# A change to a kernel

A Trainium2 kernel in Tile for eight cores. Each change is traced through the code before it is run; then its result is given, and at the end why.

## The inputs

From the reference program:

~~~python
D_MODEL = 1024
BATCH = 1
SEQ = 256
DEPTH = 1
MEM_LEN = 256
POOL_WINDOWS = (2, 4, 8, 16)
N_POOL_GROUPS = 4
D_POOL = D_MODEL
POOL_GROUP = D_POOL // N_POOL_GROUPS
D_LRU = D_MODEL
N_LRU_HEADS = 4
LRU_BLOCK = D_LRU // N_LRU_HEADS
CONV_WIDTH = 4
RG_C = 8.0
N_XATTN_HEADS = 4
XATTN_HEAD_DIM = D_MODEL // N_XATTN_HEADS
N_EXPERTS = 32
TOP_K = 4
D_EXPERT = D_MODEL
SWIGLU_LIMIT = 7.0
SWIGLU_ALPHA = 1.702
EXPERT_BLOCK = 256
RMS_EPS = 1e-6
OFF_POOL = 0
OFF_LRU_X = OFF_POOL + D_POOL
OFF_LRU_Y = OFF_LRU_X + D_LRU
OFF_GATE_A = OFF_LRU_Y + D_LRU
OFF_GATE_B = OFF_GATE_A + D_MODEL
D_IN_TOTAL = OFF_GATE_B + D_MODEL
kernel_name = "hybrid_pool_rglru_xattn_moe"
~~~

The reference program's inputs, by name, type and shape, before any split over the cores:

~~~text
x: bfloat16 [1, 256, 1024]
mem: bfloat16 [1, 256, 1024]
norm_mix: bfloat16 [1, 1024]
w_in: bfloat16 [1, 1024, 5120]
w_pool_group: bfloat16 [1, 4, 256, 256]
pool_scale: bfloat16 [1, 1024]
w_pool_proj: bfloat16 [1, 1024, 1024]
conv_w: bfloat16 [1, 4, 1024]
conv_b: bfloat16 [1, 1024]
lru_w_a: bfloat16 [1, 4, 256, 256]
lru_b_a: bfloat16 [1, 1024]
lru_w_x: bfloat16 [1, 4, 256, 256]
lru_b_x: bfloat16 [1, 1024]
lru_lambda: bfloat16 [1, 1024]
w_lru_proj: bfloat16 [1, 1024, 1024]
w_mix_out: bfloat16 [1, 1024, 1024]
norm_xattn: bfloat16 [1, 1024]
norm_mem: bfloat16 [1, 1024]
w_q: bfloat16 [1, 1024, 1024]
w_kv: bfloat16 [1, 1024, 2048]
w_o: bfloat16 [1, 1024, 1024]
norm_moe: bfloat16 [1, 1024]
w_router: bfloat16 [1, 1024, 32]
b_router: bfloat16 [1, 32]
w_gate_up: bfloat16 [1, 32, 1024, 2048]
b_gate_up: bfloat16 [1, 32, 2048]
w_down: bfloat16 [1, 32, 1024, 1024]
b_down: bfloat16 [1, 32, 1024]
norm_final: bfloat16 [1024]
~~~

## The kernel

This version passes the check below.

~~~python
import numpy as np
import ml_dtypes
import concourse.bass as bass
from concourse import mybir
from concourse.mybir import AluOpType as ALU, ActivationFunctionType as AF, AxisListType as AX
BF = mybir.dt.bfloat16
F16 = mybir.dt.float16
F32 = mybir.dt.float32
C8 = ("core_a", "core_b", "hbm")
C4 = ("core_a", "core_b")
GROUPS = [list(range(8))]
CAP = 64
RING = 33
def input_shard_spec():
    return {
        "w_pool_group": (None, C4, None, "hbm"),
        "lru_w_a": (None, C4, None, "hbm"),
        "lru_w_x": (None, C4, None, "hbm"),
        "pool_scale": (None, C8),
        "lru_b_a": (None, C8),
        "lru_b_x": (None, C8),
        "lru_lambda": (None, C8),
        "conv_w": (None, None, C4),
        "conv_b": (None, C4),
        "w_pool_proj": (None, None, C8),
        "w_lru_proj": (None, None, C8),
        "w_mix_out": (None, None, C8),
        "w_o": (None, None, C8),
        "w_q": (None, None, C4),
        "w_router": (None, C8, None),
        "w_gate_up": (None, C8, None, None),
        "b_gate_up": (None, C8, None),
        "w_down": (None, C8, None, None),
        "b_down": (None, C8, None),
    }
def _pool_matrices():
    t = np.arange(256)
    out = np.zeros((4, 256, 256), np.float32)
    for gi, w in enumerate((2, 4, 8, 16)):
        d = t[None, :] - t[:, None]
        out[gi] = ((d >= 0) & (d < w)) / np.minimum(t + 1, w)[None, :] - np.eye(256)
    return out
def kernel(tc, ins, outs):
    nc = tc.nc
    bf = ml_dtypes.bfloat16
    eye = np.eye(128, dtype=np.float32)
    early = np.concatenate([eye.astype(bf).view(np.uint16), eye.astype(np.float16).view(np.uint16)], 1)
    c_early = nc.inline_tensor(np.ascontiguousarray(early).view(np.float32), name="c_early")
    tri = (np.arange(128)[:, None] < np.arange(128)[None, :]).astype(np.float16)
    iot = np.broadcast_to(np.arange(128) % CAP - 1000.0, (128, 128)).astype(np.float16)
    f16s = np.ascontiguousarray(np.concatenate([tri, iot], 1)).view(np.float32)
    blk = (np.arange(128)[:, None] // 4 == np.arange(128)[None, :] // 4).astype(np.float32)
    c_late = nc.inline_tensor(np.ascontiguousarray(np.concatenate([eye, blk, f16s], 1)), name="c_late")
    c_pool = nc.inline_tensor(_pool_matrices().astype(np.float16), name="c_pool")
    V, S, P, T = nc.vector, nc.scalar, nc.gpsimd, nc.tensor
    pid_sp = nc.sync.partition_id()
    pid_pl = nc.gpsimd.partition_id()
    pid_v = nc.vector.partition_id()
    pid_s = nc.scalar.partition_id()
    stream = []
    def sdma(out, in_, lag=3):
        d = nc.sync.dma_start(out=out, in_=in_)
        if len(stream) >= lag:
            tc.add_manual_dep(
                d.ins,
                stream[-lag].ins.name,
                mybir.DependencyInfo(mybir.DependencyClass.Sync, mybir.DependencyReason.DATA),
                reason="throttle",
            )
        stream.append(d)
        return d
    def mm(out, lhsT, rhs, start, stop, skip=False):
        return T.matmul(out, lhsT=lhsT, rhs=rhs, start=start, stop=stop, skip_group_check=skip)
    def gather(name, dst, src, pat="R p f -> S p R f", sizes=None):
        with tc.collective(replica_groups=GROUPS, shared_outs=[dst], sems=1, stream=name) as cc:
            inc = cc.remote_dma_broadcast_einops(dst, src, remote_sem=cc.sems[0], repeat=pat, sizes=sizes)
            cc.wait_inc(cc.sems[0], inc, acquire=[dst])
    with (
        tc.sbuf_pool(name="const", bufs=1) as cp,
        tc.sbuf_pool(name="ring", bufs=RING) as ring,
        tc.sbuf_pool(name="act", bufs=1) as ap,
    ):
        def wt(name):
            return ring.tile([128, 2048], BF, name=name, tag="w")
        x_sb = wt("x_sb")[:].rearrange("p (t d) -> p t d", t=2)
        xv = ins["x"][0].rearrange("(t p) d -> p t d", t=2)
        for t in range(2):
            sdma(x_sb[:, t, :], xv[:, t, :])
        ce = cp.tile([128, 128], F32, name="ce")
        S.dma_start(out=ce[:], in_=c_early[:])
        ones16 = cp.tile([128, 512], F16, name="ones16")
        V.memset(ones16[:], 1.0)
        eps = cp.tile([128, 2], F32, name="eps")
        V.memset(eps[:], 1e-6)
        identb = ce[:, 0:64].bitcast(BF)
        ident16 = ce[:, 64:128].bitcast(F16)
        va = cp.tile([22, 128], BF, name="va")
        vb = cp.tile([25, 128], BF, name="vb")
        def rows8(t):
            return t[0, :].rearrange("(k p) -> k p", p=128)
        S.dma_start(out=va[0:8, :], in_=rows8(ins["norm_mix"]))
        S.dma_start(out=va[8:16, :], in_=ins["conv_w"][0].rearrange("w (k p) -> (w k) p", p=128))
        S.dma_start(out=va[16:18, :], in_=ins["conv_b"][0, :].rearrange("(k p) -> k p", p=128))
        for i, n in enumerate(("lru_b_a", "lru_b_x", "lru_lambda", "pool_scale")):
            P.dma_start(out=va[18 + i:19 + i, :], in_=ins[n][:, :])
        pm = cp.tile([128, 2, 256], F16, name="pm")
        P.dma_start(out=pm[:], in_=c_pool[bass.ds(pid_pl // 2, 1)].rearrange("o (t p) n -> p (o t) n", p=128))
        P.dma_start(out=vb[0:8, :], in_=rows8(ins["norm_mem"]))
        P.dma_start(out=vb[8:16, :], in_=rows8(ins["norm_xattn"]))
        P.dma_start(out=vb[16:24, :], in_=rows8(ins["norm_moe"]))
        P.dma_start(out=vb[24:25, :], in_=ins["norm_moe"][:, bass.ds(pid_pl * 128, 128)])
        cl = cp.tile([128, 384], F32, name="cl")
        P.dma_start(out=cl[:], in_=c_late[:])
        ident32 = cl[:, 0:128]
        blk32 = cl[:, 128:256]
        tri16 = cl[:, 256:320].bitcast(F16)
        iota = cl[:, 320:384].bitcast(F16)
        w_r = cp.tile([128, 32], BF, name="w_r")
        P.dma_start(out=w_r[:], in_=ins["w_router"][0])
        br = cp.tile([128, 32], BF, name="br")
        P.dma_start(out=br[:], in_=ins["b_router"][0, :].partition_broadcast(128))
        bgu = cp.tile([128, 128], BF, name="bgu")
        V.memset(bgu[64:128, :], 0.0)
        P.dma_start(out=bgu[0:64, :], in_=ins["b_gate_up"][0].rearrange("e (r p) -> (e r) p", p=128))
        bdn = cp.tile([4, 1024], BF, name="bdn")
        P.dma_start(out=bdn[:], in_=ins["b_down"][0])
        gfin = cp.tile([128, 256], BF, name="gfin")
        P.dma_start(
            out=gfin[:],
            in_=ins["norm_final"][:].rearrange("(q n) -> q n", q=4).unsqueeze(0).to_broadcast([32, 4, 256]),
        )
        onesb = cp.tile([128, 1], BF, name="onesb")
        V.memset(onesb[:], 1.0)
        mhalf = cp.tile([128, 2], F32, name="mhalf")
        V.memset(mhalf[:], -0.5)
        msg5 = cp.tile([128, 2, 97], F32, name="msg5")
        wi = ins["w_in"][0].rearrange("(k p) c -> p k c", p=128)
        def k8(ap_, w):
            return ap_.rearrange("p (k c) -> p k c", c=w)
        t_ = wt("w_lx")
        w_lx = k8(t_[:], 256)
        sdma(w_lx, wi[:, :, bass.ds(1024 + (pid_sp // 2) * 256, 256)])
        t_ = wt("w_misc")
        w_a, w_x, w_pg = (k8(t_[:, 1024 + i * 256:1280 + i * 256], 128) for i in range(3))
        x_own = k8(t_[:, 1792:2048], 128)
        w_ge = k8(t_[:, 0:1024], 128)
        sdma(w_a, ins["lru_w_a"][0, 0].rearrange("(k p) c -> p k c", p=128), lag=4)
        sdma(w_x, ins["lru_w_x"][0, 0].rearrange("(k p) c -> p k c", p=128), lag=4)
        sdma(w_ge, wi[:, :, bass.ds(2048 + pid_sp * 128, 128)], lag=4)
        t_ = wt("w_pl")
        w_pl = k8(t_[:], 256)
        sdma(w_pl, wi[:, :, bass.ds((pid_sp // 2) * 256, 256)], lag=4)
        sdma(w_pg, ins["w_pool_group"][0, 0].rearrange("(k p) c -> p k c", p=128), lag=4)
        sdma(x_own, xv[:, :, bass.ds(pid_sp * 128, 128)], lag=4)
        m_sb = wt("m_sb")[:].rearrange("p (t d) -> p t d", t=2)
        sdma(m_sb, ins["mem"][0].rearrange("(t p) d -> p t d", t=2))
        def own_cols(dst, name):
            sdma(dst, ins[name][0].rearrange("(k p) c -> p k c", p=128))
        def own_rows8(dst, name):
            sdma(dst, ins[name][0].rearrange("(p k) c -> p k c", k=8))
        t_ = wt("w_gab")
        w_ga, w_gb = k8(t_[:, 0:1024], 128), k8(t_[:, 1024:2048], 128)
        sdma(w_ga, wi[:, :, bass.ds(3072 + pid_sp * 128, 128)])
        sdma(w_gb, wi[:, :, bass.ds(4096 + pid_sp * 128, 128)])
        t_ = wt("w_ppl")
        w_pp, w_lp = k8(t_[:, 0:1024], 128), k8(t_[:, 1024:2048], 128)
        own_rows8(w_pp, "w_pool_proj")
        own_rows8(w_lp, "w_lru_proj")
        wkv = ins["w_kv"][0].rearrange("(k p) c -> p k c", p=128)
        w_k = k8(wt("w_k")[:], 256)
        sdma(w_k, wkv[:, :, bass.ds((pid_sp // 2) * 256, 256)])
        w_v = k8(wt("w_v")[:], 256)
        sdma(w_v, wkv[:, :, bass.ds(1024 + (pid_sp // 2) * 256, 256)])
        w_q = k8(wt("w_q")[:], 256)
        own_cols(w_q, "w_q")
        t_ = wt("w_moo")
        w_mo, w_oo = k8(t_[:, 0:1024], 128), k8(t_[:, 1024:2048], 128)
        own_rows8(w_mo, "w_mix_out")
        own_cols(w_oo, "w_o")
        wgu_t, wdn_t = [], []
        for e in range(4):
            for k in range(8):
                t = wt("wgu%d_%d" % (e, k))
                sdma(t[:], ins["w_gate_up"][0, e, k * 128:(k + 1) * 128, :])
                wgu_t.append(t)
            for k in range(4):
                t = wt("wdn%d_%d" % (e, k))
                td = t[:].rearrange("p (j n) -> p j n", j=2)
                sdma(td, ins["w_down"][0, e, k * 256:(k + 1) * 256, :].rearrange("(j p) n -> p j n", p=128))
                wdn_t.append(td)
        man = tc.manual_schedule(engines={mybir.EngineType.PE, mybir.EngineType.Activation, mybir.EngineType.DVE})
        man.__enter__()
        warm = cp.tile([128, 2], F32, name="warm")
        S.activation(warm[:, 0:1], eps[:, 0:1], AF.Sqrt)
        na = [0]
        def a1(name, dt=F32, shape=(128, 256)):
            na[0] += 1
            return ap.tile(list(shape), dt, name=name, tag="A1", bufs=7)
        def rstd_of(ss, n, name):
            ms = cp.tile([128, n], F32, name=name + "_ms")
            P.tensor_scalar(ms[:], ss, 1e-6, None, ALU.add)
            rs = cp.tile([128, n], F32, name=name + "_rs")
            P.tensor_tensor(rs[:], ms[:], mhalf[:, 0:n], ALU.pow)
            return rs
        def rsqrt_act(ss, p0, p1, n, name):
            sd = cp.tile([128, n], F32, name=name + "_sd")
            S.activation(sd[p0:p1, :], ss, AF.Sqrt, bias=eps[p0:p1, 0:1])
            rs = cp.tile([128, n], F32, name=name + "_rs")
            V.reciprocal(rs[p0:p1, :], sd[p0:p1, :])
            return rs
        with tc.psum_pool(name="ps", bufs=1) as ps:
            def bank(tag, shape, dt=F32, name=None):
                bufs = {"tr": 2, "mm": 4, "sm": 2}[tag]
                return ps.tile(shape, dt, name=name or tag, tag=tag, bufs=bufs)
            def spin(n, name):
                wz = bank("sm", [128, 512], name=name)
                for i in range(n):
                    mm(wz[:], ones16[:, 0:128], ones16[:], True, True)
            veca = cp.tile([128, 22], F32, name="veca")
            vecb = cp.tile([128, 25], F32, name="vecb")
            def vc(i):
                return veca[:, i:i + 1]
            spin(14, "warm0")
            vps = bank("tr", [128, 22], BF)
            T.transpose(vps[:], va[:], identb[0:22, 0:22])
            def sumsq(src, t, ss, name, eng):
                junk = ap.tile([128, 1024], BF, name=name + "_junk%d" % t, tag="T2", bufs=6)
                if eng is S:
                    S.activation(junk[:], src[:, t, :], AF.Square, scale=1.0 / 32, accum_out=ss[:, t:t + 1])
                else:
                    V.scalar_tensor_tensor(junk[:], src[:, t, :], 1.0 / 1024, src[:, t, :], ALU.mult, ALU.mult, accum_out=ss[:, t:t + 1])
            def norm_rest(src, ss, gv, name):
                rs = rsqrt_act(ss[:], 0, 128, 2, name)
                dg = ap.tile([128, 2, 128], F16, name=name + "_dg", tag="dg")
                for t in range(2):
                    V.tensor_scalar(dg[:, t, :], ident16, rs[:, t:t + 1], None, ALU.mult)
                hT = ap.tile([128, 8, 256], F16, name=name + "_T", tag=name + "_T")
                for k2 in range(4):
                    pt = bank("tr", [128, 2, 256])
                    for kk in range(2):
                        k = k2 * 2 + kk
                        for t in range(2):
                            mm(pt[:, kk, t * 128:(t + 1) * 128], src[:, t, k * 128:(k + 1) * 128], dg[:, t, :], True, True)
                    for kk in range(2):
                        k = k2 * 2 + kk
                        if kk == 0:
                            V.tensor_scalar(hT[:, k, :], pt[:, kk, :], gv[:, k:k + 1], None, ALU.mult)
                        else:
                            S.activation(hT[:, k, :], pt[:, kk, :], AF.Copy, scale=gv[:, k:k + 1])
                return hT
            x_ss = cp.tile([128, 2], F32, name="x_ss")
            sumsq(x_sb, 0, x_ss, "x", S)
            sumsq(x_sb, 1, x_ss, "x", V)
            V.tensor_copy(veca[:], vps[:])
            hT = norm_rest(x_sb, x_ss, veca, "x")
            def z_tile(w, c0, name):
                z = bank("mm", [128, 256], F32, name=name)
                for k in range(8):
                    mm(z[:], w[:, k, c0:c0 + 128], hT[:, k, :], k == 0, k == 7)
                return z
            lam = vc(20)
            sc8 = cp.tile([128, 10], F32, name="sc8")
            S.activation(sc8[:, 0:1], lam, AF.Abs)
            S.activation(sc8[:, 1:2], sc8[:, 0:1], AF.Exp, scale=-1.0)
            V.tensor_scalar(sc8[:, 2:3], sc8[:, 1:2], 1.0, None, ALU.add)
            S.activation(sc8[:, 3:4], sc8[:, 2:3], AF.Ln)
            V.tensor_scalar(sc8[:, 4:5], lam, 0.0, None, ALU.min)
            V.tensor_sub(sc8[:, 5:6], sc8[:, 4:5], sc8[:, 3:4])
            ls4 = sc8[:, 6:7]
            ls8 = sc8[:, 7:8]
            V.tensor_scalar(ls4, sc8[:, 5:6], 4.0, None, ALU.mult)
            V.tensor_scalar(ls8, sc8[:, 5:6], 8.0, None, ALU.mult)
            bh = cp.tile([128, 2], F32, name="bh")
            V.tensor_scalar(bh[:], veca[:, 18:20], 0.5, None, ALU.mult)
            xr = ap.tile([128, 2, 256], F32, name="xr", tag="T2", bufs=6)
            xr16 = ap.tile([128, 2, 256], F16, name="xr16")
            for i in range(2):
                z = z_tile(w_lx, i * 128, "zl")
                S.activation(xr[:, i, :], z[:], AF.Identity, scale=vc(14 + i), bias=vc(16 + i))
                for w in (2, 1):
                    s = 3 - w
                    V.scalar_tensor_tensor(xr[:, i, s:], z[:, 0:256 - s], vc(8 + 2 * w + i), xr[:, i, s:], ALU.mult, ALU.add)
                V.tensor_copy(xr16[:, i, 0:3], xr[:, i, 0:3])
                V.scalar_tensor_tensor(xr16[:, i, 3:], z[:, 0:253], vc(8 + i), xr[:, i, 3:], ALU.mult, ALU.add)
            upt = ap.tile([128, 2, 256], F16, name="upt")
            for t in range(2):
                z = bank("mm", [128, 256], F32, name="zp")
                for k in range(8):
                    mm(z[:], hT[:, k, t * 128:(t + 1) * 128], w_pl[:, k, :], k == 0, k == 7)
                S.activation(upt[:, t, :], z[:], AF.Copy)
            zg = z_tile(w_ge, 0, "zg")
            gs_ = a1("gs_")
            S.activation(gs_[:], zg[:], AF.Square, scale=0.044715 ** 0.5)
            gt_ = a1("gt_")
            V.scalar_tensor_tensor(gt_[:], gs_[:], 1.0, zg[:], ALU.add, ALU.mult)
            tr_ = a1("tr_")
            ti_ = a1("ti_")
            for w, o, b in ((w_a, tr_, 0), (w_x, ti_, 1)):
                z = bank("mm", [128, 256], F32, name="zab")
                for k in range(2):
                    mm(z[:], w[:, k, :], xr16[:, k, :], k == 0, k == 1)
                S.activation(o[:], z[:], AF.Tanh, scale=0.5, bias=bh[:, b:b + 1])
            a2_ = a1("a2_")
            S.activation(a2_[:], tr_[:], AF.Exp, scale=ls8, bias=ls8)
            a_ = a1("a_")
            S.activation(a_[:], tr_[:], AF.Exp, scale=ls4, bias=ls4)
            gh_ = a1("gh_")
            S.activation(gh_[:], gt_[:], AF.Tanh, scale=0.7978845608028654)
            V.tensor_scalar(a2_[:], a2_[:], 1.0, None, ALU.min)
            mu = a1("mu")
            V.memset(mu[:, 0:1], 1.0)
            S.activation(mu[:, 1:], a2_[:, 1:], AF.Sqrt, scale=-1.0, bias=1.0)
            pT = ap.tile([128, 2, 256], F16, name="pT")
            for c in range(2):
                z = bank("mm", [128, 256], F32, name="zq")
                for t in range(2):
                    mm(z[:], upt[:, t, c * 128:(c + 1) * 128], pm[:, t, :], t == 0, t == 1)
                S.activation(pT[:, c, :], z[:], AF.Copy)
            ix = a1("ix")
            V.scalar_tensor_tensor(
                ix[:], ti_[:], 1.0, xr16[:].rearrange("p k n -> p (k n)")[:, bass.ds((pid_v % 2) * 256, 256)], ALU.add, ALU.mult
            )
            gl = ap.tile([128, 256], F32, name="gl")
            V.scalar_tensor_tensor(gl[:], gh_[:], 1.0, zg[:], ALU.add, ALU.mult)
            b_ = a1("b_")
            V.scalar_tensor_tensor(b_[:], mu[:], 0.5, ix[:], ALU.mult, ALU.mult)
            hs = a1("hs")
            V.tensor_tensor_scan(hs[:], a_[:], b_[:], 0.0, ALU.mult, ALU.add)
            ms2 = ap.tile([128, 256], F16, name="ms2")
            V.scalar_tensor_tensor(ms2[:], hs[:], 0.5, gl[:], ALU.mult, ALU.mult)
            z = bank("mm", [128, 256], F32, name="zr")
            for c in range(2):
                mm(z[:], w_pg[:, c, :], pT[:, c, :], c == 0, c == 1)
            ms1 = ap.tile([128, 256], F16, name="ms1")
            S.activation(ms1[:], z[:], AF.Copy, scale=vc(21))
            SC = "R (a k) f -> S (R a) k f"
            G1a = ap.tile([128, 8, 256], F16, name="G1a", tag="GA")
            gather("e1a", G1a[:], ms1[:], SC, dict(k=8))
            G1b = ap.tile([128, 8, 256], F16, name="G1b", tag="GB")
            gather("e1b", G1b[:], ms2[:], SC, dict(k=8))
            vps = bank("sm", [128, 25], BF)
            T.transpose(vps[:], vb[:], identb[0:25, 0:25])
            V.tensor_copy(vecb[:], vps[:])
            xT = ap.tile([128, 256], F32, name="xT")
            pt = bank("sm", [128, 256], BF)
            for t in range(2):
                T.transpose(pt[:, t * 128:(t + 1) * 128], x_own[:, t, :], identb)
            V.tensor_copy(xT[:], pt[:])
            m_ss = cp.tile([128, 2], F32, name="m_ss")
            sumsq(m_sb, 0, m_ss, "mem", S)
            sumsq(m_sb, 1, m_ss, "mem", V)
            ta = ap.tile([128, 256], F32, name="ta")
            tb = ap.tile([128, 256], F32, name="tb")
            zga = z_tile(w_ga, 0, "zgate")
            zgb = z_tile(w_gb, 0, "zgate")
            memT = norm_rest(m_sb, m_ss, vecb, "mem")
            S.activation(ta[:], zga[:], AF.Tanh, scale=0.5)
            S.activation(tb[:], zgb[:], AF.Tanh, scale=0.5)
            ya = bank("mm", [128, 256], F32, name="ya")
            for c in range(8):
                mm(ya[:], w_pp[:, c, :], G1a[:, c, :], c == 0, c == 7)
            V.scalar_tensor_tensor(ta[:], ta[:], 1.0, ya[:], ALU.add, ALU.mult)
            yb = bank("mm", [128, 256], F32, name="yb")
            for c in range(8):
                mm(yb[:], w_lp[:, c, :], G1b[:, c, :], c == 0, c == 7)
            V.scalar_tensor_tensor(tb[:], tb[:], 1.0, yb[:], ALU.add, ALU.mult)
            mT = ap.tile([128, 256], F16, name="mT")
            V.tensor_add(mT[:], ta[:], tb[:])
            G2 = ap.tile([128, 8, 256], F16, name="G2", tag="x_T")
            gather("e2", G2[:], mT[:], SC, dict(k=8))
            kT = ap.tile([128, 2, 256], F32, name="kT", tag="T2", bufs=6)
            for c in range(2):
                z = bank("mm", [128, 256], F32, name="zk")
                for k in range(8):
                    mm(z[:], w_k[:, k, c * 128:(c + 1) * 128], memT[:, k, :], k == 0, k == 7)
                S.activation(kT[:, c, :], z[:], AF.Copy)
            vv = ap.tile([128, 2, 256], F16, name="vv")
            for t in range(2):
                z = bank("mm", [128, 256], F32, name="zv")
                for k in range(8):
                    mm(z[:], memT[:, k, t * 128:(t + 1) * 128], w_v[:, k, :], k == 0, k == 7)
                S.activation(vv[:, t, :], z[:], AF.Copy)
            wqg = ap.tile([128, 8, 256], F16, name="wqg", tag="GQ")
            for k in range(8):
                V.tensor_scalar(wqg[:, k, :], w_q[:, k, :], vecb[:, 8 + k:9 + k], None, ALU.mult)
            wrg = cp.tile([128, 32], F32, name="wrg")
            V.tensor_scalar(wrg[:], w_r[:], vecb[:, 24:25], None, ALU.mult)
            bps = bank("sm", [128, 64], BF)
            T.transpose(bps[:], bgu[0:64, :], identb[0:64, 0:64])
            bguT = cp.tile([128, 64], F32, name="bguT")
            V.tensor_copy(bguT[:], bps[:])
            z = bank("mm", [128, 256], F32, name="zmo")
            for c in range(8):
                mm(z[:], w_mo[:, c, :], G2[:, c, :], c == 0, c == 7)
            x1h = ap.tile([128, 2, 128], F16, name="x1h")
            x1o = ap.tile([128, 2, 128], F32, name="x1o")
            def tp(t):
                return t[:].rearrange("d (s t p) -> d t s p", s=8, t=2)
            def sp(t):
                return t[:].rearrange("d t (s p) -> d t s p", s=8)
            for dst in (x1h, x1o):
                for t in range(2):
                    V.scalar_tensor_tensor(sp(dst)[:, t], tp(z)[:, t], 0.5, tp(xT)[:, t], ALU.mult, ALU.add)
            G3 = ap.tile([128, 8, 256], F16, name="G3", tag="GB")
            gather("e3", G3[:], x1h[:].rearrange("p t n -> p (t n)"))
            zt = [bank("sm", [128, 128], F32, name="zt%d" % t) for t in range(2)]
            for t in range(2):
                mm(zt[t][:], x1o[:, t, :], ident32, True, False)
            xs = ap.tile([128, 8, 128], F16, name="xs", tag="T2", bufs=6)
            V.tensor_copy(xs[:], G3[:, :, bass.ds((pid_v % 2) * 128, 128)])
            sq = ap.tile([128, 8, 128], BF, name="sq", tag="T2", bufs=6)
            S.activation(sq[:], G3[:, :, bass.ds((pid_s % 2) * 128, 128)], AF.Square, scale=1.0 / 32)
            qT = ap.tile([128, 2, 128], F32, name="qT")
            for c in range(2):
                z = bank("mm", [128, 256], F32, name="zq")
                for k in range(8):
                    mm(z[:, 0:128], wqg[:, k, c * 128:(c + 1) * 128], xs[:, k, :], k == 0, k == 7)
                V.tensor_scalar(qT[:, c, :], z[:, 0:128], 1.0 / 16, None, ALU.mult)
            zs = bank("tr", [128, 64])
            for k in range(8):
                mm(zs[:, 0:1], sq[:, k, :], onesb[:], k == 0, k == 7)
            ssq = cp.tile([128, 1], F32, name="ssq")
            V.tensor_copy(ssq[:], zs[:, 0:1])
            rq = rstd_of(ssq[:], 1, "rq")
            sps = bank("mm", [128, 256], F32, name="sps")
            for c in range(2):
                mm(sps[:], qT[:, c, :], kT[:, c, :], c == 0, c == 1)
            mx = cp.tile([128, 1], F32, name="mx")
            V.reduce_max(mx[:], sps[:], AX.X)
            nb = cp.tile([128, 1], F32, name="nb")
            V.tensor_scalar(nb[:], mx[:], rq[:], -1.0, ALU.mult, ALU.mult)
            pr = ap.tile([128, 256], F16, name="pr")
            psm = cp.tile([128, 1], F32, name="psm")
            S.activation(pr[:], sps[:], AF.Exp, scale=rq[:], bias=nb[:], accum_out=psm[:])
            rp = cp.tile([128, 1], F32, name="rp")
            V.reciprocal(rp[:], psm[:])
            dgp = ap.tile([128, 128], F16, name="dgp")
            V.tensor_scalar(dgp[:], ident16, rp[:], None, ALU.mult)
            prT = ap.tile([128, 256], F16, name="prT")
            pt = bank("tr", [128, 256], F32)
            for t in range(2):
                mm(pt[:, t * 128:(t + 1) * 128], pr[:, t * 128:(t + 1) * 128], dgp[:], True, True)
            V.tensor_copy(prT[:, 0:128], pt[:, 0:128])
            S.activation(prT[:, 128:256], pt[:, 128:256], AF.Copy)
            oT = ap.tile([128, 256], F16, name="oT")
            z = bank("mm", [128, 256], F32, name="zo")
            for c in range(2):
                for t in range(2):
                    mm(z[:, c * 128:(c + 1) * 128], vv[:, t, c * 128:(c + 1) * 128], prT[:, t * 128:(t + 1) * 128], t == 0, t == 1)
            V.tensor_copy(oT[:, 0:128], z[:, 0:128])
            S.activation(oT[:, 128:256], z[:, 128:256], AF.Copy)
            S.activation(warm[:, 1:2], eps[:, 0:1], AF.Sqrt)
            G4 = ap.tile([128, 8, 256], F16, name="G4", tag="GA")
            gather("e4", G4[:], oT[:])
            wz = bank("mm", [128, 512], name="warm1")
            for i in range(8):
                mm(wz[:], ones16[:, 0:128], ones16[:], True, True)
            g4 = G4[:].rearrange("p (h t) (c n) -> p h c t n", t=2, c=2)
            z = bank("mm", [128, 2, 128], F32, name="zx2")
            for h in range(4):
                for c in range(2):
                    mm(z[:], w_oo[:, h * 2 + c, :], g4[:, h, c], h == 0 and c == 0, h == 3 and c == 1)
            for t in range(2):
                for h in range(4):
                    for c in range(2):
                        mm(zt[t][:], g4[:, h, c, t, :], w_oo[:, h * 2 + c, :], False, h == 3 and c == 1)
            x2T = ap.tile([128, 2, 128], F32, name="x2T")
            V.tensor_add(x2T[:], z[:], x1o[:])
            zl = bank("tr", [128, 2, 32])
            for t in range(2):
                mm(zl[:, t, :], x2T[:, t, :], wrg[:], True, True)
            x2h = msg5[:].rearrange("p t n -> p (t n)").bitcast(F16).rearrange("p (t n) -> p t n", t=2)
            jq = ap.tile([128, 128], BF, name="jq")
            for t in range(2):
                S.activation(jq[:], zt[t][:], AF.Square, scale=1.0 / 32, accum_out=msg5[:, t, 96:97])
                V.tensor_copy(x2h[:, t, 0:128], zt[t][:])
            V.tensor_copy(msg5[:, :, 64:96], zl[:])
            G5 = ap.tile([128, 8, 194], F32, name="G5", tag="GQ")
            g5h = G5[:].rearrange("p r n -> p (r n)").bitcast(F16).rearrange("p (r n) -> p r n", r=8)
            gather("e5", G5[:], msg5[:].rearrange("p t n -> p (t n)"))
            xpad = ap.tile([128, 2, 1024], F16, name="xpad", tag="x_T")
            P.memset(xpad[:], 0.0)
            V.tensor_copy(xpad[:, :, bass.ds(pid_v * 128, 128)], x2h[:, :, 0:128])
        with tc.psum_pool(name="ps2", bufs=1, reuse_waits="tile") as ps2:
            def gu(name, shape=(128, 8, CAP), dt=F32):
                return ps2.tile(list(shape), dt, name=name, tag="gu", bufs=3)
            def ypt(name, shape, dt=F32):
                return ps2.tile(list(shape), dt, name=name, tag="yp")
            acc = [ps2.tile([128, 2, 512], F32, name="acc%d" % t, tag="acc%d" % t) for t in range(2)]
            for t in range(2):
                for n in range(2):
                    mm(acc[t][:, n, :], ident16, xpad[:, t, n * 512:(n + 1) * 512], True, False)
            wz = ypt("warm2", [128, 512])
            for i in range(8):
                mm(wz[:], ones16[:, 0:128], ones16[:], True, True)
            lsum = cp.tile([128, 2, 33], F32, name="lsum")
            g5f = G5[:].rearrange("p r (t n) -> p t n r", t=2)
            V.reduce_sum(lsum[:, :, 32:33], g5f[:, :, 96:97, :], AX.X)
            r2sd = cp.tile([128, 2], F32, name="r2sd")
            S.activation(r2sd[:], lsum[:, :, 32], AF.Sqrt, bias=eps[:, 0:1])
            V.reduce_sum(lsum[:, :, 0:32], g5f[:, :, 64:96, :], AX.X)
            r2 = cp.tile([128, 2], F32, name="r2")
            V.reciprocal(r2[:], r2sd[:])
            lg = cp.tile([128, 2, 32], F32, name="lg")
            m8 = cp.tile([128, 2, 8], F32, name="m8")
            mk16 = cp.tile([128, 2, 4], F16, name="mk16")
            for t in range(2):
                V.scalar_tensor_tensor(lg[:, t, :], lsum[:, t, 0:32], r2[:, t:t + 1], br[:], ALU.mult, ALU.add)
            for t in range(2):
                V.max(m8[:, t, :], lg[:, t, :])
            for t in range(2):
                V.tensor_scalar(mk16[:, t, :], lg[:, t, bass.ds(pid_v * 4, 4)], m8[:, t, 3:4], None, ALU.is_ge)
            pz = ypt("pz", [128, 2, 4])
            mm(pz[:, 0, :], tri16, mk16[:, 0, :], True, True)
            mm(pz[:, 1, :], tri16, mk16[:, 1, :], True, False)
            mm(pz[:, 1, :], ones16[:, 0:128], mk16[:, 0, :], False, True)
            pos = cp.tile([128, 2, 4], F32, name="pos")
            V.scalar_tensor_tensor(pos[:], mk16[:], -1000.0, pz[:], ALU.mult, ALU.add)
            Pm = ap.tile([128, 2, 4, CAP], F16, name="Pm")
            for t in range(2):
                for e in range(4):
                    V.tensor_scalar(Pm[:, t, e, :], iota[:, 0:CAP], pos[:, t, e:e + 1], r2[:, t:t + 1], ALU.is_equal, ALU.mult)
            xg = ap.tile([128, 8, 4 * CAP], F16, name="xg", tag="mem_T")
            for d2 in range(4):
                z = gu("zxg%d" % d2, (128, 2, 256))
                for dd in range(2):
                    d = d2 * 2 + dd
                    for t in range(2):
                        mm(z[:, dd, :], g5h[:, d, t * 194:t * 194 + 128], Pm[:, t, :, :].rearrange("p e s -> p (e s)"), t == 0, t == 1)
                V.tensor_scalar(xg[:, 2 * d2, :], z[:, 0, :], vecb[:, 16 + 2 * d2:17 + 2 * d2], None, ALU.mult)
                S.activation(xg[:, 2 * d2 + 1, :], z[:, 1, :], AF.Copy, scale=vecb[:, 17 + 2 * d2:18 + 2 * d2])
            gps, ups, has, yps = {}, {}, {}, {}
            def bias(e, h):
                pst = gu("g%d_%d" % (h, e))
                (ups if h else gps)[e] = pst
                r0 = e * 16 + h * 8
                S.activation(pst[:], bguT[:, r0:r0 + 8].unsqueeze(2).to_broadcast([128, 8, CAP]), AF.Copy)
            def guk(e, h, k):
                pst = (ups if h else gps)[e]
                w = wgu_t[e * 8 + k]
                for f in range(8):
                    c0 = h * 1024 + f * 128
                    mm(pst[:, f, :], w[:, c0:c0 + 128], xg[:, k, e * CAP:(e + 1) * CAP], False, k == 7, skip=True)
            def act_g(e):
                g_ = ap.tile([128, 512], F32, name="g_", tag="T2", bufs=6)
                V.tensor_scalar(g_[:], gps[e][:].rearrange("p f s -> p (f s)"), 7.0, None, ALU.min)
                th = ap.tile([128, 512], F32, name="th", tag="T2", bufs=6)
                S.activation(th[:], g_[:], AF.Tanh, scale=0.851)
                return g_, th
            def act_u(e, g_, th):
                u_ = ap.tile([128, 512], F32, name="u_", tag="T2", bufs=6)
                V.tensor_scalar(u_[:], ups[e][:].rearrange("p f s -> p (f s)"), 7.0, -7.0, ALU.min, ALU.max)
                V.scalar_tensor_tensor(u_[:], u_[:], 1.0, g_[:], ALU.add, ALU.mult)
                ha = ap.tile([128, 8, CAP], F16, name="ha", tag="ha", bufs=2)
                V.scalar_tensor_tensor(ha[:].rearrange("p f s -> p (f s)"), th[:], 1.0, u_[:], ALU.add, ALU.mult)
                has[e] = ha
            def down(e):
                yp = ypt("yp", [128, 512])
                for f in range(8):
                    w = wdn_t[e * 4 + f // 2]
                    for n in range(2):
                        mm(yp[n * 64:(n + 1) * 64, :], has[e][:, f, :], w[:, f % 2, n * 512:(n + 1) * 512], f == 0, f == 7)
                yps[e] = yp
            def ycopy(e):
                ys = ap.tile([128, 512], BF, name="ys", tag="ys", bufs=2)
                V.tensor_copy(ys[:, 0:256], yps[e][:, 0:256])
                S.activation(ys[:, 256:512], yps[e][:, 256:512], AF.Copy)
                yps[e] = ys
            def combine(e):
                for t in range(2):
                    for n in range(2):
                        mm(acc[t][:, n, :], gmT[n * 64:(n + 1) * 64, e, t, :], yps[e][n * 64:(n + 1) * 64, :], False, e == 3)
            bias(0, 0)
            bias(0, 1)
            for k in range(8):
                guk(0, 0, k)
                guk(0, 1, k)
            nm = cp.tile([128, 2], F32, name="nm")
            V.tensor_scalar(nm[:], m8[:, :, 0], -1.0, None, ALU.mult)
            gt = cp.tile([128, 2, 32], F32, name="gt")
            gs = cp.tile([128, 2], F32, name="gs")
            for t in range(2):
                S.activation(gt[:, t, :], lg[:, t, :], AF.Exp, bias=nm[:, t:t + 1])
                V.scalar_tensor_tensor(gt[:, t, :], lg[:, t, :], m8[:, t, 3:4], gt[:, t, :], ALU.is_ge, ALU.mult)
            V.reduce_sum(gs[:], gt[:], AX.X)
            rg = cp.tile([128, 2], F32, name="rg")
            V.reciprocal(rg[:], gs[:])
            go = cp.tile([128, 2, 4], F32, name="go")
            for t in range(2):
                V.tensor_scalar(go[:, t, :], gt[:, t, bass.ds(pid_v * 4, 4)], rg[:, t:t + 1], None, ALU.mult)
            goh = cp.tile([128, 2, 4], F32, name="goh")
            V.tensor_scalar(goh[:], go[:], 0.5, None, ALU.mult)
            go16 = cp.tile([128, 2, 4], BF, name="go16")
            V.tensor_copy(go16[:], go[:])
            Gm = ap.tile([128, 2, 4, 2 * CAP], BF, name="Gm", tag="T2", bufs=6)
            for t in range(2):
                for e in range(4):
                    V.tensor_scalar(Gm[:, t, e, :], iota, pos[:, t, e:e + 1], goh[:, t, e:e + 1], ALU.is_equal, ALU.mult)
            bias(1, 0)
            g0 = act_g(0)
            act_u(0, *g0)
            bias(1, 1)
            bias(2, 0)
            for k in range(8):
                guk(1, 0, k)
            gmT = ap.tile([128, 4, 2, 128], BF, name="gmT")
            pt = ypt("gmp", [128, 4, 2, 128], BF)
            for e in range(4):
                for t in range(2):
                    T.transpose(pt[:, e, t, :], Gm[:, t, e, :], identb)
            V.tensor_copy(gmT[:, 0:2], pt[:, 0:2])
            V.tensor_copy(gmT[:, 2:4], pt[:, 2:4])
            goT = cp.tile([4, 2, 128], BF, name="goT")
            for k in range(8):
                guk(1, 1, k)
            pt = ypt("gop", [128, 2, 128], BF)
            for t in range(2):
                T.transpose(pt[0:4, t, :], go16[:, t, :], identb)
            V.tensor_copy(goT[:], pt[0:4, :, :])
            g1 = act_g(1)
            act_u(1, *g1)
            bias(2, 1)
            bias(3, 0)
            down(0)
            ycopy(0)
            for k in range(8):
                guk(2, 0, k)
            for t in range(2):
                for n in range(2):
                    mm(acc[t][:, n, :], goT[:, t, :], bdn[:, n * 512:(n + 1) * 512], False, False)
            combine(0)
            for k in range(8):
                guk(2, 1, k)
            g2 = act_g(2)
            act_u(2, *g2)
            bias(3, 1)
            down(1)
            ycopy(1)
            for k in range(8):
                guk(3, 0, k)
            combine(1)
            for k in range(8):
                guk(3, 1, k)
            down(2)
            ycopy(2)
            g3 = act_g(3)
            act_u(3, *g3)
            S.activation(warm[:, 0:1], eps[:, 0:1], AF.Sqrt)
            combine(2)
            down(3)
            ycopy(3)
            combine(3)
            par = ap.tile([128, 2, 1024], BF, name="par", tag="x_T")
            rsm = ap.tile([128, 256], BF, name="rsm")
            for t in range(2):
                V.tensor_copy(par[:, t, 0:512], acc[t][:, 0, :])
                S.activation(par[:, t, 512:1024], acc[t][:, 1, :], AF.Copy)
            for t in range(2):
                p0, p1 = t * 64, t * 64 + 64
                with tc.collective(replica_groups=GROUPS, shared_outs=[rsm[p0:p1, :]], shared_ins=[par[:, t, :]], sems=1, stream="e6%d" % t) as cc:
                    inc = cc.remote_dma_broadcast_einops(
                        rsm[p0:p1, :], par[:, t, :], remote_sem=cc.sems[0], reduce="R (S p) n -> S p n",
                        sizes={"S": 8}, op=ALU.add, strict_dest=False,
                    )
                    cc.wait_inc(cc.sems[0], inc, acquire=[rsm[p0:p1, :]], acquire_for_writing=[par[:, t, :]])
            fsq = ap.tile([128, 256], BF, name="fsq", tag="ms1")
            fss = cp.tile([128, 1], F32, name="fss")
            fin = ap.tile([128, 256], BF, name="fin")
            ov = outs[0][0].rearrange("(s t p) (q n) -> t (p q) s n", s=8, t=2, q=4)
            for t in range(2):
                p0, p1 = t * 64, t * 64 + 64
                S.activation(fsq[p0:p1, :], rsm[p0:p1, :], AF.Square, scale=1.0 / 32, accum_out=fss[p0:p1, :])
                fz = ypt("fz", [128, 512])
                mm(fz[p0:p1, 0:1], blk32[p0:p1, p0:p1], fss[p0:p1, :], True, True)
                rf = rsqrt_act(fz[p0:p1, 0:1], p0, p1, 1, "rf%d" % t)
                V.scalar_tensor_tensor(fin[p0:p1, :], rsm[p0:p1, :], rf[p0:p1, :], gfin[p0:p1, :], ALU.mult, ALU.mult)
                og = ap.tile([64, 8, 256], BF, name="og%d" % t, tag="GB" if t else "GA")
                gather("e7%d" % t, og[:], fin[p0:p1, :])
                (nc.scalar if t else nc.sync).dma_start(out=ov[t], in_=og[:])
        man.__exit__(None, None, None)
~~~

## The check

Each version is built for the chip and then run in the instruction-level simulator with its race detector on. The run must end, and the outputs must be finite and agree with the reference within bounds. A version can fail by a data race, a semaphore race, a deadlock, NaN or inf, wrong values, a read of memory that it has not written, or a refusal by the build. The simulator fills memory that was never written with NaN and refuses most reads of bytes that still belong to an earlier tile. Tile gives a tile its slot at its first write; tiles of one tag take their slots in the order in which the code first writes them, while other ready work may be reordered; a deadlock over slots is found when the kernel is built.

## Change 1, to the kernel above

~~~diff
--- before.py
+++ after.py
@@ -48,9 +48,8 @@
     c_early = nc.inline_tensor(np.ascontiguousarray(early).view(np.float32), name="c_early")
     tri = (np.arange(128)[:, None] < np.arange(128)[None, :]).astype(np.float16)
     iot = np.broadcast_to(np.arange(128) % CAP - 1000.0, (128, 128)).astype(np.float16)
-    f16s = np.ascontiguousarray(np.concatenate([tri, iot], 1)).view(np.float32)
-    blk = (np.arange(128)[:, None] // 4 == np.arange(128)[None, :] // 4).astype(np.float32)
-    c_late = nc.inline_tensor(np.ascontiguousarray(np.concatenate([eye, blk, f16s], 1)), name="c_late")
+    blk = (np.arange(128)[:, None] // 4 == np.arange(128)[None, :] // 4).astype(np.float16)
+    c_late = nc.inline_tensor(np.ascontiguousarray(np.concatenate([tri, iot, blk], 1)), name="c_late")
     c_pool = nc.inline_tensor(_pool_matrices().astype(np.float16), name="c_pool")
     V, S, P, T = nc.vector, nc.scalar, nc.gpsimd, nc.tensor
     pid_sp = nc.sync.partition_id()
@@ -109,12 +108,13 @@
         P.dma_start(out=vb[8:16, :], in_=rows8(ins["norm_xattn"]))
         P.dma_start(out=vb[16:24, :], in_=rows8(ins["norm_moe"]))
         P.dma_start(out=vb[24:25, :], in_=ins["norm_moe"][:, bass.ds(pid_pl * 128, 128)])
-        cl = cp.tile([128, 384], F32, name="cl")
+        cl = cp.tile([128, 384], F16, name="cl")
         P.dma_start(out=cl[:], in_=c_late[:])
-        ident32 = cl[:, 0:128]
-        blk32 = cl[:, 128:256]
-        tri16 = cl[:, 256:320].bitcast(F16)
-        iota = cl[:, 320:384].bitcast(F16)
+        tri16 = cl[:, 0:128]
+        iota = cl[:, 128:256]
+        ib32 = cp.tile([128, 2, 128], F32, name="ib32")
+        ident32 = ib32[:, 0, :]
+        blk32 = ib32[:, 1, :]
         w_r = cp.tile([128, 32], BF, name="w_r")
         P.dma_start(out=w_r[:], in_=ins["w_router"][0])
         br = cp.tile([128, 32], BF, name="br")
@@ -142,7 +142,6 @@
         sdma(w_lx, wi[:, :, bass.ds(1024 + (pid_sp // 2) * 256, 256)])
         t_ = wt("w_misc")
         w_a, w_x, w_pg = (k8(t_[:, 1024 + i * 256:1280 + i * 256], 128) for i in range(3))
-        x_own = k8(t_[:, 1792:2048], 128)
         w_ge = k8(t_[:, 0:1024], 128)
         sdma(w_a, ins["lru_w_a"][0, 0].rearrange("(k p) c -> p k c", p=128), lag=4)
         sdma(w_x, ins["lru_w_x"][0, 0].rearrange("(k p) c -> p k c", p=128), lag=4)
@@ -151,7 +150,6 @@
         w_pl = k8(t_[:], 256)
         sdma(w_pl, wi[:, :, bass.ds((pid_sp // 2) * 256, 256)], lag=4)
         sdma(w_pg, ins["w_pool_group"][0, 0].rearrange("(k p) c -> p k c", p=128), lag=4)
-        sdma(x_own, xv[:, :, bass.ds(pid_sp * 128, 128)], lag=4)
         m_sb = wt("m_sb")[:].rearrange("p (t d) -> p t d", t=2)
         sdma(m_sb, ins["mem"][0].rearrange("(t p) d -> p t d", t=2))
         def own_cols(dst, name):
@@ -231,19 +229,22 @@
                     V.scalar_tensor_tensor(junk[:], src[:, t, :], 1.0 / 1024, src[:, t, :], ALU.mult, ALU.mult, accum_out=ss[:, t:t + 1])
             def norm_rest(src, ss, gv, name):
                 rs = rsqrt_act(ss[:], 0, 128, 2, name)
-                dg = ap.tile([128, 2, 128], F16, name=name + "_dg", tag="dg")
+                dg = ap.tile([128, 2, 2, 128], F16, name=name + "_dg", tag="dg")
                 for t in range(2):
-                    V.tensor_scalar(dg[:, t, :], ident16, rs[:, t:t + 1], None, ALU.mult)
+                    V.tensor_scalar(dg[:, 0, t, :], ident16, rs[:, t:t + 1], None, ALU.mult)
+                for t in range(2):
+                    V.scalar_tensor_tensor(dg[:, 1, t, :], ident16, rs[:, t:t + 1], dg[:, 0, t, :], ALU.mult, ALU.subtract)
                 hT = ap.tile([128, 8, 256], F16, name=name + "_T", tag=name + "_T")
                 for k2 in range(4):
                     pt = bank("tr", [128, 2, 256])
                     for kk in range(2):
                         k = k2 * 2 + kk
                         for t in range(2):
-                            mm(pt[:, kk, t * 128:(t + 1) * 128], src[:, t, k * 128:(k + 1) * 128], dg[:, t, :], True, True)
+                            for lo in range(2):
+                                mm(pt[:, kk, t * 128:(t + 1) * 128], src[:, t, k * 128:(k + 1) * 128], dg[:, lo, t, :], lo == 0, lo == 1)
                     for kk in range(2):
                         k = k2 * 2 + kk
-                        if kk == 0:
+                        if k2 % 2 == 0:
                             V.tensor_scalar(hT[:, k, :], pt[:, kk, :], gv[:, k:k + 1], None, ALU.mult)
                         else:
                             S.activation(hT[:, k, :], pt[:, kk, :], AF.Copy, scale=gv[:, k:k + 1])
@@ -253,6 +254,7 @@
             sumsq(x_sb, 1, x_ss, "x", V)
             V.tensor_copy(veca[:], vps[:])
             hT = norm_rest(x_sb, x_ss, veca, "x")
+            x_own = ap.tile([128, 2, 128], BF, name="x_own")
             def z_tile(w, c0, name):
                 z = bank("mm", [128, 256], F32, name=name)
                 for k in range(8):
@@ -282,6 +284,7 @@
                     V.scalar_tensor_tensor(xr[:, i, s:], z[:, 0:256 - s], vc(8 + 2 * w + i), xr[:, i, s:], ALU.mult, ALU.add)
                 V.tensor_copy(xr16[:, i, 0:3], xr[:, i, 0:3])
                 V.scalar_tensor_tensor(xr16[:, i, 3:], z[:, 0:253], vc(8 + i), xr[:, i, 3:], ALU.mult, ALU.add)
+            V.tensor_copy(x_own[:], x_sb[:, :, bass.ds(pid_v * 128, 128)])
             upt = ap.tile([128, 2, 256], F16, name="upt")
             for t in range(2):
                 z = bank("mm", [128, 256], F32, name="zp")
@@ -341,6 +344,8 @@
             vps = bank("sm", [128, 25], BF)
             T.transpose(vps[:], vb[:], identb[0:25, 0:25])
             V.tensor_copy(vecb[:], vps[:])
+            V.tensor_copy(ident32, ident16)
+            V.tensor_copy(blk32, cl[:, 256:384])
             xT = ap.tile([128, 256], F32, name="xT")
             pt = bank("sm", [128, 256], BF)
             for t in range(2):
@@ -440,15 +445,13 @@
             pt = bank("tr", [128, 256], F32)
             for t in range(2):
                 mm(pt[:, t * 128:(t + 1) * 128], pr[:, t * 128:(t + 1) * 128], dgp[:], True, True)
-            V.tensor_copy(prT[:, 0:128], pt[:, 0:128])
-            S.activation(prT[:, 128:256], pt[:, 128:256], AF.Copy)
+            V.tensor_copy(prT[:], pt[:])
             oT = ap.tile([128, 256], F16, name="oT")
             z = bank("mm", [128, 256], F32, name="zo")
             for c in range(2):
                 for t in range(2):
                     mm(z[:, c * 128:(c + 1) * 128], vv[:, t, c * 128:(c + 1) * 128], prT[:, t * 128:(t + 1) * 128], t == 0, t == 1)
-            V.tensor_copy(oT[:, 0:128], z[:, 0:128])
-            S.activation(oT[:, 128:256], z[:, 128:256], AF.Copy)
+            V.tensor_copy(oT[:], z[:])
             S.activation(warm[:, 1:2], eps[:, 0:1], AF.Sqrt)
             G4 = ap.tile([128, 8, 256], F16, name="G4", tag="GA")
             gather("e4", G4[:], oT[:])
@@ -486,10 +489,10 @@
                 return ps2.tile(list(shape), dt, name=name, tag="gu", bufs=3)
             def ypt(name, shape, dt=F32):
                 return ps2.tile(list(shape), dt, name=name, tag="yp")
-            acc = [ps2.tile([128, 2, 512], F32, name="acc%d" % t, tag="acc%d" % t) for t in range(2)]
+            acc = [[ps2.tile([128, 512], F32, name="acc%d%d" % (t, n), tag="acc%d%d" % (t, n)) for n in range(2)] for t in range(2)]
             for t in range(2):
                 for n in range(2):
-                    mm(acc[t][:, n, :], ident16, xpad[:, t, n * 512:(n + 1) * 512], True, False)
+                    mm(acc[t][n][:], ident16, xpad[:, t, n * 512:(n + 1) * 512], True, False)
             wz = ypt("warm2", [128, 512])
             for i in range(8):
                 mm(wz[:], ones16[:, 0:128], ones16[:], True, True)
@@ -527,8 +530,11 @@
                     d = d2 * 2 + dd
                     for t in range(2):
                         mm(z[:, dd, :], g5h[:, d, t * 194:t * 194 + 128], Pm[:, t, :, :].rearrange("p e s -> p (e s)"), t == 0, t == 1)
-                V.tensor_scalar(xg[:, 2 * d2, :], z[:, 0, :], vecb[:, 16 + 2 * d2:17 + 2 * d2], None, ALU.mult)
-                S.activation(xg[:, 2 * d2 + 1, :], z[:, 1, :], AF.Copy, scale=vecb[:, 17 + 2 * d2:18 + 2 * d2])
+                for d in (2 * d2, 2 * d2 + 1):
+                    if d2 % 2 == 0:
+                        V.tensor_scalar(xg[:, d, :], z[:, d % 2, :], vecb[:, 16 + d:17 + d], None, ALU.mult)
+                    else:
+                        S.activation(xg[:, d, :], z[:, d % 2, :], AF.Copy, scale=vecb[:, 16 + d:17 + d])
             gps, ups, has, yps = {}, {}, {}, {}
             def bias(e, h):
                 pst = gu("g%d_%d" % (h, e))
@@ -563,13 +569,12 @@
                 yps[e] = yp
             def ycopy(e):
                 ys = ap.tile([128, 512], BF, name="ys", tag="ys", bufs=2)
-                V.tensor_copy(ys[:, 0:256], yps[e][:, 0:256])
-                S.activation(ys[:, 256:512], yps[e][:, 256:512], AF.Copy)
+                S.activation(ys[:], yps[e][:], AF.Copy)
                 yps[e] = ys
             def combine(e):
                 for t in range(2):
                     for n in range(2):
-                        mm(acc[t][:, n, :], gmT[n * 64:(n + 1) * 64, e, t, :], yps[e][n * 64:(n + 1) * 64, :], False, e == 3)
+                        mm(acc[t][n][:], gmT[n * 64:(n + 1) * 64, e, t, :], yps[e][n * 64:(n + 1) * 64, :], False, e == 3)
             bias(0, 0)
             bias(0, 1)
             for k in range(8):
@@ -627,7 +632,7 @@
                 guk(2, 0, k)
             for t in range(2):
                 for n in range(2):
-                    mm(acc[t][:, n, :], goT[:, t, :], bdn[:, n * 512:(n + 1) * 512], False, False)
+                    mm(acc[t][n][:], goT[:, t, :], bdn[:, n * 512:(n + 1) * 512], False, False)
             combine(0)
             for k in range(8):
                 guk(2, 1, k)
@@ -636,25 +641,30 @@
             bias(3, 1)
             down(1)
             ycopy(1)
-            for k in range(8):
+            for k in range(2):
                 guk(3, 0, k)
             combine(1)
-            for k in range(8):
+            for k in range(2):
                 guk(3, 1, k)
             down(2)
             ycopy(2)
+            guk(3, 0, 2)
+            guk(3, 1, 2)
+            combine(2)
+            for k in range(3, 8):
+                guk(3, 0, k)
+                guk(3, 1, k)
             g3 = act_g(3)
             act_u(3, *g3)
             S.activation(warm[:, 0:1], eps[:, 0:1], AF.Sqrt)
-            combine(2)
             down(3)
             ycopy(3)
             combine(3)
             par = ap.tile([128, 2, 1024], BF, name="par", tag="x_T")
             rsm = ap.tile([128, 256], BF, name="rsm")
             for t in range(2):
-                V.tensor_copy(par[:, t, 0:512], acc[t][:, 0, :])
-                S.activation(par[:, t, 512:1024], acc[t][:, 1, :], AF.Copy)
+                V.tensor_copy(par[:, t, 0:512], acc[t][0][:])
+                S.activation(par[:, t, 512:1024], acc[t][1][:], AF.Copy)
             for t in range(2):
                 p0, p1 = t * 64, t * 64 + 64
                 with tc.collective(replica_groups=GROUPS, shared_outs=[rsm[p0:p1, :]], shared_ins=[par[:, t, :]], sems=1, stream="e6%d" % t) as cc:
~~~

### Trace

1. The diff in order.
 - `c_late` becomes float16 `tri, iot, blk`, 384 columns. `cl` becomes F16 [128,384], and a new tile `ib32` F32 [128,2,128] holds `ident32` and `blk32`.
 - `x_own` leaves columns 1792:2048 of `w_misc`, and its `sdma` goes. A new `ap` tile `x_own` BF [128,2,128] is filled by a Vector copy from `x_sb`.
 - `dg` doubles to [128,2,2,128], with a residual half and two matmuls per block. Evacuation alternates engine by `k2`.
 - Two Vector copies fill `ident32` and `blk32`.
 - `prT` and `oT` are evacuated by Vector alone, and `ys` by Scalar alone.
 - `acc` becomes four one-bank tiles, tags `acc00` to `acc11`.
 - `xg` evacuation alternates by `d2`.
 - Expert 3's `guk` calls are reordered around `combine(1)`, `down(2)` and `combine(2)`.
 - The `par` reads follow `acc[t][n]`.

2. Constants. `cl` is 128 x 384 float16 and so is `c_late`, so the Pool DMA casts nothing. `tri16` is 0:128, `iota` 128:256 and blk 256:384, in the order of the concatenate. The entries are 0, 1 and integers from -1000 to -937, all exact in float16. Who writes `ident32` before `mm(zt[t][:], x1o[:, t, :], ident32, True, False)`? `V.tensor_copy(ident32, ident16)` stands after the `vecb` copy, before `zt`. `blk32` is copied next and is read first in the final norm. Both reads have a writer earlier in the code.

3. `x_own`. The former DMA took columns pid*128 of both row tiles of x. The copy `V.tensor_copy(x_own[:], x_sb[:, :, bass.ds(pid_v * 128, 128)])` takes the same columns from `x_sb`, whose row tile t was loaded from `xv[:, t, :]`. The largest offset is 896, and 896+128=1024 stays inside. The transposes read the new tile later. Values are equal.

4. Can the later read of `x_sb` close a ring cycle? The ring has 33 slots. Eleven tiles precede the experts (x, lx, misc, pl, m, gab, ppl, k, v, q, moo), and the experts add 48, for 59. Tile 33 is the first to need a released slot, such as that of tile 0, `x_sb`, or of tile 1, `w_lx`. The new copy follows Vector ops whose only ring tiles are `x_sb` (tile 0) and `w_lx` (tile 1); they also need the vectors in `va`. None of these is behind tile 33, so there is no cycle.

5. `dg` arithmetic. `dg[:,0,t]` is fp16(rs) on the diagonal. `dg[:,1,t]` is ident*rs minus that: the rounding residual with a plus sign, zero off the diagonal. The two matmuls add src*hi and src*lo. `pt` is [128,2,256] F32, one 2 KiB bank, and holds four groups in sequence. For the first block lo=0 has start and sets its columns' bits, and lo=1 adds. The next block's start clears the bank's bits but not the data, and by then the first block needs no more adds. The last block runs the same way. The Trainium skill (PSUM) states exactly this: bits are cleared, not data. Each pt is now read by one engine, k2 = 0, 2 by Vector and 1, 3 by Scalar. All eight k of `hT` are written.

6. PSUM banks. In `ps2`, four `acc` tags at 2048 B take 4 banks, `gu` has 3 slots of 8*64*4=2048 B, and `yp` takes 1. The sum is 8, equal to the capacity. Each acc bank gets one start, from `xpad`, then the bias matmuls and combines without start. A start in another bank clears nothing here. `xg`: d = 2*d2 and 2*d2+1 read z index d%2 = 0, 1 with `vecb` columns 16+d, so all eight are covered.

7. Reordered expert 3. k=0,1 of h=0 run, then `combine(1)`, then k=0,1 of h=1, `down(2)`, `ycopy(2)`, k=2 of both, `combine(2)`, and k=3..7 of both. Each half gets k=0..7 once, before `act_g(3)` and `act_u(3)`. Does a weight load wait on something later? `wgu3_7` is tile 11+36+7=54, the 22nd to take a released slot, and by the order of the last reads it takes that of a `wgu1` tile, read last by `guk(1, 1, k)`. `wdn3_3` is tile 58 and likewise takes the slot of a `wgu1` tile. Both are finished earlier. The gu first-write order (0,0),(0,1),(1,0),(1,1),(2,0),(2,1),(3,0),(3,1) is unchanged. `yp` takes `down(3)` after `ycopy(2)`, and `ys` has two slots: e=2 reuses that of e=0, read by `combine(0)`. No cycle appears.

8. Evacuations. Vector and Scalar read F32 PSUM and write F16 or BF in SBUF, which is legal. The neighbouring same-engine and cross-engine dependencies are tile accesses that the framework orders.

9. SBUF space. Growth: `dg` +512, `x_own` +512, `ib32` +1024, `cl` -768, so +1280 B per partition. Is the total near the limit? Ring: 33*4096 = 135168.
 Act pool after the change:
 - T2 6*2048=12288; A1 7*1024=7168; dg 1024; x_T, mem_T, GA, GB 16384; GQ 8*194*4=6208. Sum 43072.
 - Twelve tiles of 1024 (xr16, upt, pT, gl, xT, ta, tb, vv, x1o, qT, x2T, Pm): 12288, sum 55360.
 - Ten of 512 (ms1, ms2, mT, x1h, pr, prT, oT, rsm, fin, x_own): 5120, sum 60480.
 - dgp and jq 512; ha 2048, ys 2048, gmT 2048. Sum 67136.

10. Const pool, sizes rounded to 32 B: ce 512, ones16 1024, eps 32, va 256, vb 256, pm 1024, cl 768, ib32 1024 make 4896. w_r 64, br 64, bgu 256, bdn 2048, gfin 512, onesb 32, mhalf 32, msg5 800 bring 8704. warm 32, veca 96, vecb 128, sc8 64, bh 32, wrg 128, bguT 256 bring 9440. lsum 288, lg 256, m8 64, mk16 32, pos 32, gt 256, go, goh and go16 96, goT 512 bring 10976. Twenty-three statistics tiles of 32 bring 11712.

11. Total: 135168+67136+11712 = 214016 B. The Trainium skill (SBUF) gives 224 KiB less 16 KiB of descriptor scratch, about 208 KiB = 212992 B. The total exceeds it by 1024 B. The kernel before has 214016-1280 = 212736 B, 256 B under, which agrees with its building. Without any rounding of the small tiles about 850 B vanish, leaving roughly 213160 B, still slightly over. No tag shares the new bytes: `ib32` and `x_own` have their own default tags, and `dg` has one slot sized to its maximum. The pools const, ring and act are all open together.

12. Weighing. Values, PSUM groups, slot order and reads before writes all close. The one place that does not close is SBUF space, where 1280 added bytes meet a margin of 256. It would be met at the build, before any run. The uncertainty is in the skill's "about" 208 KiB. The forecast is a refusal by the build for lack of SBUF space.

Verdict before the run: the build refuses it (chance of passing: 30 in 100).

### Result

The version was refused by the build.

~~~text
ValueError: Not enough space for pool "act" with 65.5625 kb per partition, max_allocated=0 in MemoryType.SB. There was 64.40625 kb per partition left
Pool allocated at kernel.py:93
~~~

## Trying a fix

Steps 9 to 11 found this: 65.5625 kb is step 9's 67136 B for `act`. The pool had 64.40625 kb, 65952 B, so 1184 B are missing. Finished `upt` and `pT` can lend their 1024 B slots to the later `qT` and `Pm`, freeing 2048 B.

~~~diff
--- before.py
+++ after.py
@@ -416,5 +416,5 @@
             sq = ap.tile([128, 8, 128], BF, name="sq", tag="T2", bufs=6)
             S.activation(sq[:], G3[:, :, bass.ds((pid_s % 2) * 128, 128)], AF.Square, scale=1.0 / 32)
-            qT = ap.tile([128, 2, 128], F32, name="qT")
+            qT = ap.tile([128, 2, 128], F32, name="qT", tag="upt")
             for c in range(2):
                 z = bank("mm", [128, 256], F32, name="zq")
@@ -520,5 +520,5 @@
             pos = cp.tile([128, 2, 4], F32, name="pos")
             V.scalar_tensor_tensor(pos[:], mk16[:], -1000.0, pz[:], ALU.mult, ALU.add)
-            Pm = ap.tile([128, 2, 4, CAP], F16, name="Pm")
+            Pm = ap.tile([128, 2, 4, CAP], F16, name="Pm", tag="pT")
             for t in range(2):
                 for e in range(4):
~~~

`act` falls to 65088 B, 864 B under the space left. `upt` is last read by the matmuls that feed `pT`, and `pT` by those with `w_pg`, all ahead of `gather("e1a", ...)`. `qT` and `Pm` are first written well after it, so each new wait points backwards and closes no cycle. All four tiles are 1024 B and none is shared with a peer core. The remaining risk is a second fault that the build had not yet reached; a pass is likely. Chance of passing: 90 in 100.

The patched version passed the check.

The pass confirms that 2048 B is enough and that no second fault shows in the check. The patched version was not run on a chip. The patch cures the fault for the check: both shares are needed, since 1024 B falls short of 1184 B. It keeps the whole change and gives up only the separate slots of `qT` and `Pm`, which now wait for old readers. `pr` could likewise take the slot of `x_own`.

## Why change 1 failed

The deciding rule is in the message: a pool must fit in what the pools opened before it leave. In the code every tag of "act" costs `bufs` times its largest tile, whether or not the tiles of other tags are still in use. Before the change a margin of only 96 B protected these lines. The old `x_own` lay inside the ring tile `w_misc` and cost "act" nothing, and `dg` was half as wide. The new `ib32`, less what `cl` gave up, also made "const" 256 B larger and so left "act" that much less.

On a chip. The build refuses this version, so no program exists and nothing reaches a chip.

The trace in hindsight. The forecast was right. Steps 9 to 11 decided it: the "act" sum holds exactly, and the growth of 1280 B recounts.

Step 11's excess of 1024 B and its "256 B under" rest on the Trainium skill's approximate 208 KiB and are not the build's figures: the message gives 1184 B and, with the growth undone, 96 B. Step 12 repeats the second in "a margin of 256". The "const" sum recounts to 11712 B, and with the ring's 135168 B and the 65952 B left it makes 212832 B, 160 B below 212992 B; the printed code does not explain those 160 B. The result settles the doubt over that approximate limit. The refusal left steps 2 to 8 untested; the patched version, which keeps the lines they trace apart from two tags, ran and passed.

To carry over. When a change adds a tile with a tag of its own, moves data out of a shared ring tile, or widens a tag, in a kernel nearly filling SBUF, add up every open pool in bytes. Treat the skill's rounded 208 KiB as approximate, and compare the growth with the former margin.
